# A change to a kernel

A Trainium2 kernel in Tile. Each change is traced through the code before it is run; then its result is given, and at the end why.

## The inputs

From the reference program:

~~~python
D_MODEL = 1024
BATCH = 1
SEQ = 2048
DEPTH = 2
HEAD_DIM = 64
N_HEADS_A = D_MODEL // HEAD_DIM
WIDTH_A = N_HEADS_A * HEAD_DIM
N_Q_HEADS_B = D_MODEL // HEAD_DIM
N_KV_HEADS_B = 4
GROUP_B = N_Q_HEADS_B // N_KV_HEADS_B
WIDTH_B = N_Q_HEADS_B * HEAD_DIM
KV_WIDTH_B = N_KV_HEADS_B * HEAD_DIM
WINDOW = 128
Q_BLOCK = 128
ROT_DIM = HEAD_DIM // 4
ROPE_THETA = 500000.0
EPS = 1e-6
N_A_LAYERS = DEPTH // 2
N_B_LAYERS = DEPTH - N_A_LAYERS
kernel_name = "yoco_fox_swa_sink_hybrid"
_drawn_inputs = setup_inputs
def setup_inputs(seed: int = 0) -> dict:
    key = jax.random.key(seed)
    ks = jax.random.split(key, 20)
    f32 = jnp.float32
    in_a = 3 * WIDTH_A + N_HEADS_A + WIDTH_A
    in_b = WIDTH_B + WIDTH_B
    return {
        "x": jax.random.normal(ks[0], (BATCH, SEQ, D_MODEL), f32),
        "positions": jnp.arange(SEQ, dtype=jnp.int32),
        "norm_a_g": 1.0 + 0.02 * jax.random.normal(ks[1], (N_A_LAYERS, D_MODEL), f32),
        "w_in_a": jax.random.normal(ks[2], (N_A_LAYERS, D_MODEL, in_a), f32) * D_MODEL ** -0.5,
        "b_forget": 3.0 + 0.1 * jax.random.normal(ks[3], (N_A_LAYERS, N_HEADS_A), f32),
        "qnorm_a_g": 1.0 + 0.02 * jax.random.normal(ks[4], (N_A_LAYERS, HEAD_DIM), f32),
        "knorm_a_g": 1.0 + 0.02 * jax.random.normal(ks[5], (N_A_LAYERS, HEAD_DIM), f32),
        "w_out_a": jax.random.normal(ks[6], (N_A_LAYERS, WIDTH_A, D_MODEL), f32) * WIDTH_A ** -0.5,
        "kv_norm_g": 1.0 + 0.02 * jax.random.normal(ks[7], (D_MODEL,), f32),
        "w_kv": jax.random.normal(ks[8], (D_MODEL, 2 * KV_WIDTH_B), f32) * D_MODEL ** -0.5,
        "knorm_b_g": 1.0 + 0.02 * jax.random.normal(ks[9], (HEAD_DIM,), f32),
        "norm_b_g": 1.0 + 0.02 * jax.random.normal(ks[10], (N_B_LAYERS, D_MODEL), f32),
        "w_in_b": jax.random.normal(ks[11], (N_B_LAYERS, D_MODEL, in_b), f32) * D_MODEL ** -0.5,
        "qnorm_b_g": 1.0 + 0.02 * jax.random.normal(ks[12], (N_B_LAYERS, HEAD_DIM), f32),
        "sinks": 0.5 * jax.random.normal(ks[13], (N_B_LAYERS, N_Q_HEADS_B), f32),
        "w_out_b": jax.random.normal(ks[14], (N_B_LAYERS, WIDTH_B, D_MODEL), f32) * WIDTH_B ** -0.5,
    }
def setup_inputs(seed=0):
    import zlib
    import numpy as np
    out = dict(_drawn_inputs(seed))
    spreads = {}
    factors = {'norm_a_g': 8.0,
     'b_forget': 4.541,
     'qnorm_a_g': 8.0,
     'knorm_a_g': 8.0,
     'kv_norm_g': 8.0,
     'knorm_b_g': 8.0,
     'norm_b_g': 8.0,
     'qnorm_b_g': 8.0,
     'sinks': 200.0}
    for name, (base, spread) in spreads.items():
        noise = np.random.default_rng([zlib.crc32(name.encode()), seed]).standard_normal(out[name].shape)
        drawn = base * np.exp(spread * noise) if base else spread * noise
        out[name] = __import__('jax').numpy.asarray(drawn.astype(out[name].dtype))
    for name, factor in factors.items():
        out[name] = (out[name] * factor).astype(out[name].dtype)
    return out
~~~

## The kernel

This version passes the check below. Parts that the changes do not touch are left out, as marked.

~~~python
import math
from contextlib import ExitStack
from functools import partial
from itertools import cycle
import numpy as np
import concourse.bass as bass
import concourse.tile as tile
from concourse import mybir
from concourse._compat import with_exitstack
F32 = mybir.dt.float32
F32R = mybir.dt.float32r
BF16 = mybir.dt.bfloat16
# ... lines 13 to 15 left out
AX = mybir.AxisListType
PSUM = bass.MemoryType.PSUM
DRAM = bass.MemoryType.DRAM
P = 128
S = 2048
D = 1024
NTB = S // P
NDT = D // P
H = 16
HD = 64
NKV = 4
G = H // NKV
CH = 512
NCH = S // CH
# ... lines 30 to 36 left out
LOAD_AT = 7
PREP_AT = (284, 293, 304, 309, 314)
RAW_AT = 302
KEPT = 4 * 3 * NDT
# ... lines 41 to 46 stand in the diff
REST_AT = 3
VECTORS_AT = 8
ANGLES_AT = 11
FORGET_AT = (1, 5, 8, 9, 10, 11)
T_LAG_B = 3
V_LAG_B = 4
O_LAG_B = 8
B_AHEAD = 6
FEED_1 = 0
FEED_2 = 6
SLOTS = dict(big=8, st=4, wr=2, wh=9, wl=9, sq=2, qn=3, rot=1, ro1=1, ro2=2)
BANKS = dict(b2=3, pa=1, pb=1)
BANKS_ATT = dict(sc=3, mx=1, pa=1, pb=1, ac=1)
def r_(ap):
    return ap.bitcast(F32R)
def f_(ap):
    return ap.bitcast(F32)
class Trunk:
    def __init__(self, ctx, tc, a, out):
        self.ctx, self.tc, self.nc, self.a, self.out = ctx, tc, tc.nc, a, out
        dr = ctx.enter_context(tc.tile_pool(name="dram", bufs=1, space=DRAM))
        self.d = {
            name: dr.tile(shape, F32, name=name, tag=name)
            for name, shape in (
                ("qa", [H, P, S]),
                ("ka", [H, P, S]),
                ("va", [H, S, P]),
                ("ca", [2, H, S]),
                ("ut", [NCH, 2, NDT, P, CH]),
                ("wg", [NDT, P, 4, 2, 2, P]),
                ("gt", [D, S]),
# ... lines 78 to 83 stand in the diff
                ("vb", [NKV, S, P]),
                ("gtb", [D, S]),
            )
        }
        self.const = ctx.enter_context(tc.tile_pool(name="const", bufs=1))
        self.mem = ctx.enter_context(tc.tile_pool(name="mem", bufs=1))
# ... lines 90 to 92 left out
    def sb(self, tag, shape, dt=F32, bufs=None):
        return self.mem.tile(shape, dt, name=tag, tag=tag, bufs=bufs or SLOTS[tag])
    def psum(self, banks):
# ... lines 96 to 98 left out
        if banks is not None:
            self.banks = banks
            self.acc_open = self.tc.tile_pool(
                name="acc", bufs=1, space=PSUM, reuse_waits="tile"
            )
            self.acc = self.acc_open.__enter__()
    def ps(self, tag, shape):
        return self.acc.tile(shape, F32, name=tag, tag=tag, bufs=self.banks[tag])
    def constants(self):
# ... lines 108 to 113 left out
        def tile_(name, shape, dt=F32):
            return cp.tile(shape, dt, name=name, tag=name)
        self.ones = tile_("ones", [P, P])
# ... lines 117 to 136 left out
        self.loads = []
# ... lines 138 to 149 left out
        def row(name, src, n):
            return vector(name, n, [(slice(0, P), src.to_broadcast([P, n]))])
        self.g_a = column("g_a", a["norm_a_g"][0], NDT)
        self.bf = row("bf", a["b_forget"], H)
# ... lines 154 to 156 left out
        self.g_kv = column("g_kv", a["kv_norm_g"], NDT)
# ... lines 158 to 165 left out
        for t, src in loads:
# ... lines 167 to 179 left out
        pi = self.sb("sq", [P, NTB], I32)
# ... lines 181 to 186 left out
        pf = self.sb("qn", [P, NTB])
# ... lines 188 to 191 left out
        ang, k = self.sb("qn", sh), self.sb("sq", sh)
# ... lines 193 to 213 left out
    def rotary(self, g):
        nc = self.nc
        t = self.sb("rot", [P, 2, NTB, ROT])
        C, T = t[:, 0], t[:, 1]
        def gb(lo):
            return g[:, lo : lo + 8].unsqueeze(1).to_broadcast([P, NTB, 8])
        nc.vector.tensor_tensor(C[:, :, :8], self.cs, gb(0), ALU.mult)
        nc.vector.tensor_tensor(C[:, :, 8:], self.cs, gb(8), ALU.mult)
        nc.vector.scalar_tensor_tensor(T[:, :, :8], self.sn, -1.0, gb(8), ALU.mult, ALU.mult)
        nc.vector.tensor_tensor(T[:, :, 8:], self.sn, gb(0), ALU.mult)
# ... lines 224 to 257 stand in the diff
    ):
        nc = self.nc
        hs, ls = [], []
        parts = [(c0, w, 0)] + ([(extra[0], extra[1], w)] if extra else [])
        tw = w + (extra[1] if extra else 0)
        for dt in dts:
            if ahead is not None:
                raws = ahead[:, dt // 2 * 2 : dt // 2 * 2 + 2, :]
            elif dt % 2 == 0:
                raws = self.sb(tag, [P, 2, CH])[:, :, :tw]
                for p0, n, o in parts:
                    nc.sync.dma_start(
                        out=raws[:, :, o : o + n],
                        in_=src[dt * P : (dt + 2) * P, p0 : p0 + n].rearrange(
                            "(k p) c -> p k c", p=P
                        ),
                    )
            raw = raws[:, dt % 2, :]
            if into is None:
                h = self.sb("wh", [P, CH], F32R)[:, :tw]
                lo = self.sb("wl", [P, CH], F32R)[:, :tw]
            else:
                h, lo = into(dt)
            if gain is None:
                nc.scalar.copy(h, raw)
                nc.vector.tensor_tensor(lo, raw, f_(h), ALU.subtract)
            else:
                g = gain[:, dt : dt + 1]
                nc.scalar.activation(h, raw, AF.Copy, scale=g)
                nc.vector.scalar_tensor_tensor(lo, raw, g, f_(h), ALU.mult, ALU.subtract)
            hs.append(h)
            ls.append(lo)
# ... lines 290 to 303 stand in the diff
            C, T = rope
            t1, t2 = self.sb("ro1", [P, nh, ROT]), self.sb("ro2", [P, nh, ROT])
            def bc(tab, lo, n):
                return tab[:, tb, lo : lo + n].unsqueeze(1).to_broadcast([P, nh, n])
            nc.vector.tensor_tensor(t1, qn[:, :, :ROT], bc(C, 0, ROT), ALU.mult)
            nc.gpsimd.tensor_tensor(t2[:, :, :8], qn[:, :, 8:16], bc(T, 0, 8), ALU.mult)
            nc.gpsimd.tensor_tensor(t2[:, :, 8:], qn[:, :, :8], bc(T, 8, 8), ALU.mult)
            nc.vector.tensor_tensor(qn[:, :, :ROT], t1, t2, ALU.add)
        return qn
    def qk_transpose(self, qn, nh, gain, stage, t0, tag):
        nc = self.nc
        np_ = nh // 2
        tps = self.ps(tag, [P, np_, P])
        qf = qn.rearrange("p h d -> p (h d)")
        for j in range(np_):
            self.flip(tps[:, j, :], qf[:, j * P : (j + 1) * P])
        hv, lv = (s[:, :, t0 : t0 + P] for s in stage)
        nc.scalar.activation(r_(hv), tps, AF.Copy, scale=gain)
        nc.vector.scalar_tensor_tensor(r_(lv), tps, gain, hv, ALU.mult, ALU.subtract)
    def qk_store(self, stage, dst, p0, np_, t0, w, hi_first):
        view = dst.rearrange("(p s) r t -> s r p t", s=2)
        for which, t in enumerate(stage):
            r0 = 0 if hi_first == (which == 0) else HD
            for s in range(2):
                self.nc.sync.dma_start(
# ... lines 329 to 341 stand in the diff
            nc.sync.dma_start(
                out=f_(row[:, j * P : (j + 1) * P]), in_=f_(m[:, j : j + 1]),
# ... lines 344 to 350 stand in the diff
            if ch not in uh:
                uh[ch] = self.sb("big", [P, NDT, CH], F32R)
                ul[ch] = self.sb("big", [P, NDT, CH], F32R)
            return (u[ch][:, :, t0 : t0 + P] for u in (uh, ul))
# ... lines 355 to 373 stand in the diff
            def load_raw(dt):
                g0 = groups[0]
                nc.sync.dma_start(
                    out=raw0[:, dt : dt + 2, :],
                    in_=g0["w"][dt * P : (dt + 2) * P, g0["c0"] : g0["c0"] + CH].rearrange(
# ... lines 379 to 381 left out
            norm(
                1,
                [partial(self.load_vectors, self.loads[:1])]
                + [partial(load_raw, dt) for dt in range(0, NDT, 2)],
# ... lines 386 to 395 left out
                stages[0] = tuple(self.sb("st", [P, np_, SW]) for _ in range(2))
# ... lines 397 to 402 left out
        if later is not None:
            wg, cg, gain, spill, wsplit = later
# ... lines 405 to 412 left out
            def split_w(dt):
                g = gain[:, dt : dt + 1]
                raw, hi, lo = (self.sb("st", [P, D]) for _ in range(3))
                nc.sync.dma_start(out=raw, in_=wg[dt * P : (dt + 1) * P, cg : cg + D])
                nc.scalar.activation(r_(hi), raw, AF.Copy, scale=g)
                nc.vector.scalar_tensor_tensor(r_(lo), raw, g, hi, ALU.mult, ALU.subtract)
# ... lines 419 to 423 left out
            jobs = [partial(split_w, dt) for dt in range(NDT)]
            jobs += [
                partial(spill_u, ch, k, c0)
                for ch in range(NCH) for k in range(2) for c0 in (0, NDT // 2)
            ]
        for gi, grp in enumerate(groups):
            x2 = grp.get("extra")
            n = grp["n"] + (x2[1] if x2 else 0)
            W = self.weights(
                grp["w"], grp["c0"], grp["n"], grp["gain"], x2, ahead=None if gi else raw0
            )
            if gi == 0:
                norm(2)
# ... lines 437 to 442 stand in the diff
                        ps = self.ps("b2", [P, CH])
                        for dt in range(NDT):
                            for i, (k, u) in enumerate(((0, uh), (0, ul), (1, uh))):
                                nc.tensor.matmul(
                                    ps, W[k][dt][:, ft * P : (ft + 1) * P], u[ch][:, dt, :],
                                    start=(dt == 0 and i == 0),
# ... lines 449 to 455 stand in the diff
                        )
                continue
            q, v = grp.get("qk"), grp.get("v")
            rope = self.rotary(q["rope"]) if q and "rope" in q else None
# ... lines 460 to 465 stand in the diff
                    forget.pop(0)()
                if gi and tb in JOBS_AT and jobs:
                    jobs.pop(0)()
                us = slice(tb % 4 * P, (tb % 4 + 1) * P)
                ps = self.ps("b2", [P, CH])
# ... lines 471 to 476 stand in the diff
                            start=(dt == 0 and i == 0), stop=(dt == NDT - 1 and i == 2),
                        )
                if len(late) > QK_LAG:
# ... lines 480 to 497 stand in the diff
            if grp.get("forget"):
                forget = self.forget(z)
        for job in forget:
            job()
    def forget(self, z):
        nc = self.nc
        sh = [P, NTB, H]
        t = self.sb("st", [P, 4, NTB, H])
# ... lines 506 to 510 left out
            both = self.ps("b2", [P, 2, NTB, H])
# ... lines 512 to 522 left out
        def rows(ch):
            sc = -float(HD) ** 0.5
            tr = self.ps(("pa", "pb")[ch % 2], [H, 4, P])
# ... lines 526 to 528 left out
            hl = self.sb("wr", [H, 2, CH])
# ... lines 530 to 538 left out
    def log_sigmoid(self, z, e, u, d, r):
# ... lines 540 to 549 left out
        nc.vector.scalar_tensor_tensor(r, z, 0.0, u, ALU.min, ALU.subtract)
    def attention_a(self, w_out, result):
        nc, d = self.nc, self.d
        kbt, qbt = self.sb("big", [P, 2, S], F32R), self.sb("big", [P, 2, S], F32R)
        for i in range(2):
            nc.gpsimd.memset(f_(kbt[64:67, i, :]), -1.0)
            nc.gpsimd.memset(f_(qbt[64:67, i, :]), 1.0)
        mask_m = self.sb("rot", [P, 1024], BF16)
        nc.gpsimd.memset(mask_m, 0.0)
        nc.gpsimd.affine_select(
            out=mask_m[:, -P:], in_=mask_m[:, -P:], pattern=[[-1, P]], compare_op=ALU.is_ge,
            fill=NEG, base=0, channel_multiplier=1,
# ... lines 562 to 567 stand in the diff
        per_head = len(steps) // H
        def load_max(h):
            kb, qb = kbt[:67, h % 2, :], qbt[:67, h % 2, :]
            heads[h] = [None, kb, None, qb, None, None]
            nc.sync.dma_start(out=f_(kb[:HD, :]), in_=d["ka"][h, HD:, :])
            nc.sync.dma_start(out=f_(kb[64:66, :]), in_=d["ca"][:, h, :])
            nc.sync.dma_start(out=f_(qb[:HD, :]), in_=d["qa"][h, :HD, :])
        def load_rest(h):
            kq = self.sb("big", [P, 2, S], F32R)
            nc.sync.dma_start(out=f_(kq[:, 0, :]), in_=d["ka"][h])
            nc.sync.dma_start(out=f_(kq[:, 1, :]), in_=d["qa"][h])
            if h % 2 == 0:
                v2 = self.sb("big", [P, 2, NTB, P], F32R)
# ... lines 581 to 586 left out
        def sums(u):
            h, ch = units[u]
            nc.vector.tensor_reduce(
                part[:, h % 2, ch, :], state[u][0].rearrange("p (b i) -> p b i", i=32),
                AX.X, ALU.add, apply_transpose=True,
            )
        def recips(h, c0=0, c1=NCH):
            nr = (c1 - c0) * NSB
            ps = self.ps("sc", [nr, 32])
            nc.tensor.matmul(
                ps, part[:, h % 2, c0:c1].rearrange("p c b -> p (c b)"), self.fold,
                start=True, stop=True,
# ... lines 599 to 604 stand in the diff
        def max_pieces(h, ch):
            kb, qb = heads[h][1], heads[h][3]
            parts = 1 if ch < 2 else 2
            tiles = {}
            def piece(j, part):
                if "m" not in tiles:
                    tiles["m"] = self.sb("m", [P, 4], F32R, bufs=3)
                    if parts == 2:
                        tiles["mt"] = self.sb("mt", [P, 4, 2], bufs=2)
                m, mt = tiles["m"], tiles.get("mt")
                i = ch * 4 + j
                w = (i + 1) * P // parts
# ... lines 617 to 643 left out
        def blocks(ch, p):
# ... lines 645 to 649 left out
        def scores(n, u, p):
            h, ch = units[u]
            ka, kb, qa, qb, v, _ = heads[h]
            bl = blocks(ch, p)
            diag, last = p >= 2 * ch, p > 2 * ch
            tiles = [self.ps("sc", [P, CH]) for _ in range(1 if last else 2)]
            tw = bl[1][3] + bl[1][2]
            pf = self.sb("st", [P, 1024])
# ... lines 658 to 694 left out
        def values(item):
# ... lines 696 to 699 left out
                state[u][1] = self.ps("pa", [P, CH])
            pv = state[u][1]
            last = p == 2 * ch + 1
            for n_, (k, q0, w, off) in enumerate(blocks(ch, p)):
                for i, src in enumerate((ph, pl)):
                    nc.tensor.matmul(
                        pv[:, q0 : q0 + w], v[:, k, :], src[:, off : off + w],
                        start=(p == 0 and n_ == 0 and i == 0),
                        stop=(last and n_ == 1 and i == 1),
                    )
            if last:
                state.pop(u)
                ov = self.sb("sq", [P, CH])
                nc.scalar.copy(ov, pv)
                rows, cols = slice(h * HD, (h + 1) * HD), slice(ch * CH, (ch + 1) * CH)
                nc.sync.dma_start(out=d["om"][rows, cols], in_=ov[:HD, :])
# ... lines 716 to 722 stand in the diff
                        nc.sync.dma_start(out=f_(us[dt][k]), in_=d["ut"][ch, k, dt])
                for ft in range(NDT):
                    ps = self.ps(gate_bank, [P, CH])
                    for dt in range(NDT):
                        if dt % 4 == 0:
                            w = self.sb(next(weight_slots), [P, 2, 2, 2, P], F32R)
                            nc.sync.dma_start(
                                out=f_(w), in_=d["wg"][ft, :, dt // 2 : dt // 2 + 2]
                            )
                        for i, (wk, uk) in enumerate(((0, 0), (0, 1), (1, 0))):
                            nc.tensor.matmul(
                                ps, w[:, dt // 2 % 2, wk, dt % 2, :], us[dt][uk],
                                start=(dt == 0 and i == 0), stop=(dt == NDT - 1 and i == 2),
                            )
# ... lines 737 to 743 stand in the diff
                    )
                    yield
        pieces, done, loaded = [], 0, 0
        def more_pieces(n):
            nonlocal loaded
            while len(pieces) < n and loaded < H:
                load_max(loaded)
                if loaded:
                    load_rest(loaded)
# ... lines 753 to 758 stand in the diff
            nonlocal done
            while done < min(target, len(pieces)):
                pieces[done]()
                done += 1
        for n in range(EARLY):
            yield
            if n == REST_AT:
                load_rest(0)
            ahead(n + 1)
# ... lines 768 to 774 stand in the diff
            k = len(ready)
            if k % 4 == 0:
                Y.append(self.y_tile())
            if k != 6:
                tiles = [self.sb(t, [P, CH]) for t in ("qn", "wh", "qn", "wl")]
            else:
                mc, gr = self.sb("st", [P, 2, CH]), self.sb("st", [P, 2, CH])
                tiles = [mc[:, 0], mc[:, 1], gr[:, 0], gr[:, 1]]
            self.gated_load(0, k, tiles)
            ready.append(tiles)
        def prepare():
            nonlocal prepared
# ... lines 787 to 797 stand in the diff
            h, ch = units[u]
            if n % per_head == LOAD_AT and h + 1 < H:
                more_pieces(len(pieces) + 1)
            target = per * (n + AHEAD + 1) // per_head + 1
            ahead(target - 1)
            pending.append(scores(n, u, p))
            ahead(target)
            if len(pending) > V_LAG:
                values(pending.pop(0))
            if p == 2 * ch + 1:
                if h == H - 1 and ch in (0, NCH - 1):
                    due.append((n + SUM_LAG, (h, ch and 1, ch + 1)))
# ... lines 810 to 815 left out
                raw = self.sb("big", [P, NDT, CH])
# ... lines 817 to 825 left out
        gate_bank, weight_slots = "sc", cycle(["st", "wr"])
# ... lines 827 to 829 left out
        for _, args in due:
# ... lines 831 to 837 left out
        result.append(self.half(w_out, 0, ahead=raw, between=between))
        for _ in filler:
            pass
    def half(self, w, i, tag="wr", **more):
        bigs = [self.sb("big", [P, 4, 2, CH], F32R) for _ in range(2)]
# ... lines 843 to 846 left out
    def gated_load(self, ch, p, tiles):
        nc, d = self.nc, self.d
        rows, cols = slice(p * P, (p + 1) * P), slice(ch * CH, (ch + 1) * CH)
# ... lines 850 to 853 left out
        for s in range(2):
            h = 2 * p + s
            nc.sync.dma_start(
                out=rb[s * HD : (s + 1) * HD, :],
                in_=d["rd"][h : h + 1, cols].to_broadcast([HD, CH]),
            )
    def gated(self, p, Y, tiles):
# ... lines 861 to 863 left out
        nc.gpsimd.tensor_tensor(m, m, c, ALU.add)
        nc.vector.tensor_tensor(m, m, rb, ALU.mult)
        nc.vector.tensor_tensor(m, m, g, ALU.mult)
        nc.scalar.copy(yh, m)
        nc.vector.tensor_tensor(yl, m, f_(yh), ALU.subtract)
    def y_tile(self):
        return self.sb("big", [P, 2, 4, CH], F32R)
    def out_a(self, w, res, dst, y, first, norm):
        nc = self.nc
        W = [first, self.half(w, 1, "st")]
        for ch in range(NCH):
            more = ch + 1 < NCH
            after, tiles = None, []
            if ch == 1:
                self.load_vectors(self.late)
            def load():
                mc, gr = self.sb("st", [P, 2, CH]), self.sb("wr", [P, 2, CH])
                tiles.append((mc[:, 0], mc[:, 1], gr[:, 0], gr[:, 1]))
                self.gated_load(ch + 1, len(tiles) - 1, tiles[-1])
            if more:
                after = [self.y_tile() for _ in range(2)]
                load()
            for nh in range(2):
                ns = slice(nh * CH, (nh + 1) * CH)
                for tb in range(4):
                    t0 = ch * CH + tb * P
                    ts_ = slice(tb * P, (tb + 1) * P)
                    xr = self.sb("qn", [P, CH])
                    nc.sync.dma_start(out=xr, in_=res[t0 : t0 + P, ns])
                    if more:
                        for p in (0, 1) if nh + tb == 0 else (nh * 4 + tb + 1,):
                            if len(tiles) < NDT:
                                load()
                            if p < NDT:
                                self.gated(p, after, tiles[p])
                    ps = self.ps("b2", [P, CH])
                    for p in range(NDT):
                        for i, (k, j) in enumerate(((0, 0), (0, 1), (1, 0))):
                            nc.tensor.matmul(
                                ps, y[p // 4][:, k, p % 4, ts_], W[nh][j][p],
                                start=(p == 0 and i == 0), stop=(p == NDT - 1 and i == 2),
                            )
                    nc.vector.tensor_tensor(xr, ps, xr, ALU.add)
                    nc.sync.dma_start(out=dst[t0 : t0 + P, ns], in_=xr)
                    if ch == NCH - 1 and tb % 2:
                        norm(2 * nh + tb // 2 + 1)
            y = after
    def attention_b(self, w_out, res, dst):
        nc, d = self.nc, self.d
        units = [(i, g) for i in range(NTB) for g in range(NKV)]
        N = len(units)
        blk, st = {}, {}
        def load(i):
            k0 = max(i - 1, 0) * P
            w = (i + 1) * P - k0
            ts_ = slice(i * P, (i + 1) * P)
            t = self.sb("big", [P, 4 * 1024], F32R)
            qa = t[:, : H * P].rearrange("p (h q) -> p h q", q=P)
            ka = t[:, H * P : H * P + NKV * 256].rearrange("p (g k) -> p g k", k=256)
            k2 = t[:, H * P + NKV * 256 :].rearrange("p (g k) -> p g k", k=256)
            kd = d["kb"][:, :, k0 : k0 + w]
            nc.sync.dma_start(out=f_(qa), in_=d["qb"][:, :, ts_].rearrange("h r t -> r h t"))
            nc.sync.dma_start(out=f_(ka[:, :, :w]), in_=kd.rearrange("g r t -> r g t"))
            nc.gpsimd.memset(f_(k2[:HD, :, :w]), 0.0)
            nc.sync.dma_start(
                out=f_(k2[HD:, :, :w]), in_=kd[:, :HD, :].rearrange("g r t -> r g t")
            )
            blk[i] = [ka, k2, qa, None, None, w]
        def load_v(i):
            ts_ = slice(i * P, (i + 1) * P)
            v = self.sb("qn", [P, NKV, P], F32R)
            nc.sync.dma_start(
                out=f_(v), in_=d["vb"][:, ts_, :].rearrange("g t e -> t g e")
            )
            g = msg[:, 2 + i % 2, :].rearrange("p (c t) -> p c t", t=P)
            nc.sync.dma_start(out=g, in_=d["gtb"][:, ts_].rearrange("(c p) t -> p c t", p=P))
            blk[i][3:5] = v, g
        def scores(u):
            i, g = units[u]
            ka, k2, qa, _, _, w = blk[i]
            ps = self.ps("b2", [P, G, 2 * P])
# ... lines 945 to 966 left out
            pf = self.sb("st", [P, G, 2 * P])
            for h in range(G):
                nc.scalar.activation(
                    pf[:, h, :w], ms[:, h, :w], AF.Exp, bias=nm[:, h : h + 1],
                    scale=HD**-0.5, accum_out=rs[:, h : h + 1],
# ... lines 972 to 982 left out
            ps = self.ps("b2", [P, 2, G, P])
# ... lines 984 to 993 left out
        def values(u):
# ... lines 995 to 997 left out
            pv = self.ps("pa", [P, G, P])
# ... lines 999 to 1006 left out
            t = self.sb("wr", [P, 8, P])
# ... lines 1008 to 1018 left out
        W = [None, self.half(w_out, 1)]
        msg, php, yt = self.sb("big", [P, 4, 1024]), None, None
# ... lines 1021 to 1023 left out
        def project():
            for i in range(NTB):
                rows = slice(i * P, (i + 1) * P)
                for nh in range(2) if i else (1, 0):
                    ns = slice(nh * CH, (nh + 1) * CH)
                    xr = self.sb("sq", [P, CH])
                    nc.sync.dma_start(out=xr, in_=res[rows, ns])
                    ps = self.ps("pb", [P, CH])
# ... lines 1032 to 1041 left out
        filler, fed, total = project(), 0, NTB * 2 * NDT * 3
# ... lines 1043 to 1052 left out
                php = self.sb("big", [P, 4, 1024], F32R)
            if n == V_LAG_B:
                yt = self.sb("big", [P, 2, 2, NDT, P], F32R)
# ... lines 1056 to 1074 left out
    def layer_a(self):
        a, d = self.a, self.d
        x, w = a["x"][0], a["w_in_a"][0]
        def group(c0, heads, extra=None, **parts):
            return dict(w=w, c0=c0, n=heads * HD, gain=self.g_a, extra=extra, **parts)
        def q_(h0, nh, c0=0):
            return dict(nh=nh, gain=self.g_qa, dst=d["qa"], p0=h0 // 2, hi_first=True, c0=c0)
        def k_(h0, nh):
            return dict(nh=nh, gain=self.g_ka, dst=d["ka"], p0=h0 // 2, hi_first=False, c0=0)
        def v_(h0, nh):
            return dict(c0=0, nh=nh, h0=h0, dst=d["va"])
        groups = [
            group(2 * D, 8, v=v_(0, 8)),
            group(D, 8, qk=k_(0, 8)),
            group(D + 8 * HD, 8, qk=k_(8, 8)),
            group(0, 6, (3 * D, H), qk=q_(0, 6), forget=True),
            group(6 * HD, 6, qk=q_(6, 6)),
            group(12 * HD, 4, qk=q_(12, 4)),
            group(2 * D + 8 * HD, 8, v=v_(8, 8)),
        ]
        w_out, result = a["w_out_a"][0], []
        steps = self.attention_a(w_out, result)
        def hook(tb, dt):
# ... lines 1098 to 1104 stand in the diff
        for _ in steps:
            pass
        self.psum(BANKS)
        normed = self.normer(d["h1"])
        self.out_a(w_out, x, d["h1"], result[:2], result[2], normed[0])
        return normed
    def layer_b(self, normed):
        a, d = self.a, self.d
        w = a["w_in_b"][0]
        groups = [
            dict(
                w=a["w_kv"], c0=0, n=CH, gain=self.g_kv,
                qk=dict(
                    nh=NKV, gain=self.g_kb, dst=d["kb"], p0=0, c0=0, hi_first=True,
                    rope=self.gk16,
                ),
                v=dict(c0=NKV * HD, nh=NKV, h0=0, dst=d["vb"]),
            )
        ]
        for hf in range(2):
            groups.append(
                dict(
                    w=w, c0=hf * CH, n=CH, gain=self.g_b,
                    qk=dict(
                        nh=8, gain=self.g_qb, dst=d["qb"], p0=hf * 4, c0=0, hi_first=False,
                        rope=self.gq16,
                    ),
                )
            )
        for hf in range(2):
            groups.append(
                dict(w=w, c0=D + hf * CH, n=CH, gain=self.g_b, gate=(hf * CH, d["gtb"]))
            )
        steps = self.attention_b(a["w_out_b"][0], d["h1"], self.out[0])
# ... lines 1139 to 1145 stand in the diff
def yoco_kernel(ctx: ExitStack, tc: tile.TileContext, a: dict, out: bass.AP):
    t = Trunk(ctx, tc, a, out)
    t.constants()
    t.layer_b(t.layer_a())
_INS = [
    "x", "positions", "norm_a_g", "w_in_a", "b_forget", "qnorm_a_g", "knorm_a_g", "w_out_a",
    "kv_norm_g", "w_kv", "knorm_b_g", "norm_b_g", "w_in_b", "qnorm_b_g", "sinks", "w_out_b",
]
def kernel(**inputs):
    import concourse.bacc as _bacc
# ... lines 1156 to 1162 stand in the diff
            f"in_{name}", v.shape, mybir.dt.from_np(v.dtype), kind="ExternalInput"
        ).ap()
    out = nc.dram_tensor("out_h", (1, S, D), F32, kind="ExternalOutput").ap()
# ... lines 1166 to 1169 left out
~~~

## The check

Each version is built for the chip and then run in the instruction-level simulator with its race detector on. The run must end, and the outputs must be finite and agree with the reference within bounds. A version can fail by a data race, a semaphore race, a deadlock, NaN or inf, wrong values, a read of memory that it has not written, or a refusal by the build. The simulator fills memory that was never written with NaN and refuses most reads of bytes that still belong to an earlier tile. Tile gives a tile its slot at its first write; tiles of one tag take their slots in the order in which the code first writes them, while other ready work may be reordered; a deadlock over slots is found when the kernel is built. The race detector takes semaphore waits and drains, with what follows from them, as order. Queue order serves between TensorE's matmuls and transposes, except in the row-tile case below; on another engine it does not order a compute instruction's write after an earlier compute instruction's read, whatever the distance. It also counts as data races, when nothing orders them, two engines on one PSUM bank and 32-partition quadrant, reads included; two matmuls from different row tiles of one tiling mode into one bank and quadrant; and two Pool instructions in which different Q7 cores both read or both write the same 16 partitions, the cores being counted from each operand's start partition. A wait on an engine's compute instruction covers its earlier compute instructions. Most reads of SBUF or PSUM bytes last written under another tensor's name are refused, padding included.

## Change 1, to the kernel above

~~~diff
--- before.py
+++ after.py
@@ -41,6 +41,8 @@
 NORM_AHEAD = 2
 LOADED_AHEAD = 3
 QK_LAG = 1
+FACTOR_AT = 4
+ROW_AT = 2
 JOBS_AT = (0, 3, 6, 9)
 MAX_AT = 5
 EARLY = 24
@@ -78,6 +80,7 @@
                 ("om", [D, S]),
                 ("oc", [D, S]),
                 ("rd", [H, S]),
+                ("rr", [2, S]),
                 ("h1", [S, D]),
                 ("qb", [H, P, S]),
                 ("kb", [NKV, P, S]),
@@ -224,34 +227,57 @@
         return C, T
     def flip(self, out, in_):
         return self.nc.tensor.transpose(out, in_, self.ident)
-    def rstd(self, sm, n, count):
-        nc = self.nc
-        ss, v, r, t = (sm[:, i, :n] for i in range(4))
+    def rstd(self, sm, n, count, ss=None, out=None):
+        nc = self.nc
+        ss_, v, r, t = (sm[:, i, :n] for i in range(4))
+        ss = ss_ if ss is None else ss
         nc.vector.tensor_scalar(v, ss, 1.0 / count, EPS, ALU.mult, ALU.add)
         nc.scalar.activation(t, v, AF.Sqrt)
         nc.vector.reciprocal(r, t)
         nc.vector.tensor_tensor(t, r, r, ALU.mult)
         nc.vector.scalar_tensor_tensor(t, t, -0.5, v, ALU.mult, ALU.mult)
-        nc.vector.scalar_tensor_tensor(r, t, 1.5, r, ALU.add, ALU.mult)
-        return r
-    def norm(self, src, tb, junk):
-        nc = self.nc
+        out = r if out is None else out
+        nc.vector.scalar_tensor_tensor(out, t, 1.5, r, ALU.add, ALU.mult)
+        return out
+    def load_block(self, src, tb):
         xt = self.sb(("st", "wr")[tb % 2], [P, D])
-        nc.sync.dma_start(out=xt, in_=src[tb * P : (tb + 1) * P, :])
-        sm = self.sb("sm", [P, 4, 8], bufs=4)
-        nc.scalar.activation(
-            junk, xt.rearrange("p (c t) -> p c t", t=P), AF.Square, accum_out=sm[:, 0, :1]
+        nc_src = src[tb] if len(src.shape) == 4 else src[tb * P : (tb + 1) * P, :]
+        self.nc.sync.dma_start(
+            out=xt.rearrange("p (c t) -> p c t", t=P) if len(src.shape) == 4 else xt, in_=nc_src
         )
-        r = self.rstd(sm, 1, D)
-        nc.vector.tensor_scalar(xt, xt, r, None, ALU.mult)
         return xt
-    def norm_transpose(self, xt, uh, ul):
-        nc = self.nc
-        ps = self.ps("b2", [P, NDT, P])
-        for dt in range(NDT):
-            self.flip(ps[:, dt, :], xt[:, dt * P : (dt + 1) * P])
-        nc.scalar.copy(uh, ps)
-        nc.vector.tensor_tensor(ul, ps, f_(uh), ALU.subtract)
+    def split_block(self, xt, turned, uh, ul):
+        nc = self.nc
+        if turned:
+            u = xt.rearrange("p (c t) -> p c t", t=P)
+        else:
+            u = self.ps("b2", [P, NDT, P])
+            for dt in range(NDT):
+                self.flip(u[:, dt, :], xt[:, dt * P : (dt + 1) * P])
+        nc.scalar.copy(uh, u)
+        nc.vector.tensor_tensor(ul, u, f_(uh), ALU.subtract)
+    def block_rstd(self, xt, turned, tb, out):
+        nc = self.nc
+        sm = self.sb("sm", [P, 4, 8], bufs=3)
+        if not turned:
+            nc.scalar.activation(xt, xt, AF.Square, accum_out=sm[:, 0, :1])
+            self.rstd(sm, 1, D, out=out)
+            return
+        nc.scalar.activation(xt, xt, AF.Square)
+        sums = self.sb("ro2", [P, P])
+        nc.vector.tensor_reduce(sums, xt.rearrange("p (c t) -> p t c", t=P), AX.X, ALU.add)
+        ps = self.ps(("pa", "pb")[tb % 2], [P, 1])
+        self.tc.keep_in_program_order(
+            nc.tensor.matmul(ps, sums, self.ones[:, :1], start=True, stop=True)
+        )
+        self.rstd(sm, 1, D, ss=ps, out=out)
+    def rstd_row(self, r, i):
+        nc = self.nc
+        ps = self.ps("pa", [NTB, P])
+        self.tc.keep_in_program_order(self.flip(ps, r))
+        row = self.sb("ro1", [NTB, P])
+        nc.vector.tensor_copy(row, ps)
+        nc.sync.dma_start(out=self.d["rr"][i].rearrange("(b t) -> b t", t=P), in_=row)
     def weights(
         self, src, c0, w, gain=None, extra=None, into=None, ahead=None, tag="wr", between=None,
         dts=range(NDT),
@@ -290,14 +316,15 @@
             if between is not None and dt % 2:
                 between(dt // 2)
         return hs, ls
-    def qk_norm(self, ps, nh, tb, rope):
+    def qk_norm(self, ps, nh, tb, rope, r0):
         nc = self.nc
         pv = ps.rearrange("p (h d) -> p h d", d=HD)
         sq = self.sb("sq", [P, nh, HD])
-        nc.scalar.activation(sq, pv, AF.Square)
-        sm = self.sb("sm", [P, 4, 8], bufs=4)
+        nc.scalar.activation(sq, pv, AF.Square, scale=r0)
+        sm = self.sb("sm", [P, 4, 8], bufs=3)
         nc.vector.tensor_reduce(sm[:, 0, :nh], sq, AX.X, ALU.add)
         r = self.rstd(sm, nh, HD)
+        nc.vector.tensor_scalar(r, r, r0, None, ALU.mult)
         qn = self.sb("qn", [P, nh, HD])
         nc.vector.tensor_tensor(qn, pv, r.unsqueeze(2).to_broadcast([P, nh, HD]), ALU.mult)
         if rope is not None:
@@ -329,13 +356,22 @@
                     out=view[s, r0 : r0 + HD, p0 : p0 + np_, t0 : t0 + w],
                     in_=t[s * HD : (s + 1) * HD],
                 )
-    def v_tile(self, ps, nh, dst):
+    def v_tile(self, ps, nh, dst, r0):
         nc = self.nc
         st = self.sb("sq" if nh <= 4 else "st", [P, nh, P])
         pv = ps.rearrange("p (h d) -> p h d", d=HD)
-        nc.scalar.copy(r_(st[:, :, :HD]), pv)
-        nc.vector.tensor_tensor(r_(st[:, :, HD:]), pv, st[:, :, :HD], ALU.subtract)
+        nc.scalar.activation(r_(st[:, :, :HD]), pv, AF.Copy, scale=r0)
+        nc.vector.scalar_tensor_tensor(
+            r_(st[:, :, HD:]), pv, r0, st[:, :, :HD], ALU.mult, ALU.subtract
+        )
         nc.sync.dma_start(out=dst, in_=st)
+    def factor_rows(self, i, ch):
+        rows = self.sb("qn", [P, CH])
+        self.nc.sync.dma_start(
+            out=rows,
+            in_=self.d["rr"][i : i + 1, ch * CH : (ch + 1) * CH].to_broadcast([P, CH]),
+        )
+        return rows
     def to_row(self, m, row):
         nc = self.nc
         for j in range(4):
@@ -344,7 +380,9 @@
                 allow_slow_non_contiguous=True,
             )
     def normer(self, src):
-        uh, ul, ready = {}, {}, []
+        turned = len(src.shape) == 4
+        uh, ul, ready, blocks = {}, {}, [], {}
+        factors = self.sb("r", [P, NTB], bufs=1)
         done = [0, 0]
         def parts(tb):
             ch, t0 = divmod(tb * P, CH)
@@ -355,19 +393,21 @@
         def upto(n, loads=()):
             while done[1] < min(n, NTB):
                 while done[0] < min(done[1] + LOADED_AHEAD, NTB):
-                    _, junk = parts(done[0])
-                    ready.append(self.norm(src, done[0], junk))
+                    ready.append(self.load_block(src, done[0]))
                     done[0] += 1
-                    if done[0] > 1:
-                        for load in loads:
-                            load()
-                        loads = ()
-                self.norm_transpose(ready.pop(0), *parts(done[1]))
+                    for load in loads:
+                        load()
+                    loads = ()
+                tb = done[1]
+                blocks[tb] = ready.pop(0)
+                self.split_block(blocks[tb], turned, *parts(tb))
                 done[1] += 1
-        return upto, uh, ul
-    def projections(self, normed, groups, later=None, pre=None, hook=None):
+        def factor(tb):
+            self.block_rstd(blocks.pop(tb), turned, tb, factors[:, tb : tb + 1])
+        return upto, factor, uh, ul, factors
+    def projections(self, normed, groups, row, later=None, pre=None, hook=None):
         nc, tc = self.nc, self.tc
-        norm, uh, ul = normed
+        norm, factor, uh, ul, factors = normed
         raw0 = None
         if pre is not None:
             raw0 = self.sb("big", [P, NDT, CH])
@@ -437,6 +477,7 @@
             if "gate" in grp:
                 f0, dst = grp["gate"]
                 for ch in range(NCH):
+                    rows = self.factor_rows(row, ch)
                     for ft in range(CH // P):
                         if hook is not None and gi == len(groups) - 1:
                             hook(ch * (CH // P) + ft)
@@ -449,7 +490,8 @@
                                     stop=(dt == NDT - 1 and i == 2),
                                 )
                         sg = self.sb("st", [P, CH])
-                        nc.scalar.activation(sg, ps, AF.Silu)
+                        nc.vector.tensor_tensor(sg, ps, rows, ALU.mult)
+                        nc.scalar.activation(sg, sg, AF.Silu)
                         fr = f0 + ft * P
                         nc.sync.dma_start(
                             out=dst[fr : fr + P, ch * CH : (ch + 1) * CH], in_=sg
@@ -460,6 +502,9 @@
             late = []
             for tb in range(NTB):
                 norm(tb + NORM_AHEAD)
+                if gi == 1 and tb == ROW_AT:
+                    self.rstd_row(factors, row)
+                r0 = factors[:, tb : tb + 1]
                 if gi == 0 and pre is not None and tb in pre:
                     pre[tb]()
                 if tb in FORGET_AT and forget:
@@ -471,6 +516,8 @@
                 for dt in range(NDT):
                     if hook is not None and gi == len(groups) - 1:
                         hook(tb, dt)
+                    if gi == 0 and dt == FACTOR_AT:
+                        factor(tb)
                     for i, (u, k) in enumerate(((uh, 0), (uh, 1), (ul, 0))):
                         nc.tensor.matmul(
                             ps[:, :n], u[tb // 4][:, dt, us], W[k][dt],
@@ -480,18 +527,23 @@
                     late.pop(0)()
                 if q is not None:
                     c0 = q["c0"]
-                    qn = self.qk_norm(ps[:, c0 : c0 + q["nh"] * HD], q["nh"], tb, rope)
+                    qn = self.qk_norm(
+                        ps[:, c0 : c0 + q["nh"] * HD], q["nh"], tb, rope, r0
+                    )
                     late.append(partial(finish, q, qn, tb))
                 if grp.get("forget"):
                     if z is None:
                         z = self.sb("rot", [P, NTB, H])
-                    nc.vector.tensor_tensor(z[:, tb, :], ps[:, n - H : n], self.bf, ALU.add)
+                    nc.vector.scalar_tensor_tensor(
+                        z[:, tb, :], ps[:, n - H : n], r0, self.bf, ALU.mult, ALU.add
+                    )
                 if v is not None:
                     self.v_tile(
                         ps[:, v["c0"] : v["c0"] + v["nh"] * HD], v["nh"],
                         v["dst"][v["h0"] : v["h0"] + v["nh"], tb * P : (tb + 1) * P, :].rearrange(
                             "h t e -> t h e"
                         ),
+                        r0,
                     )
             for job in late:
                 job()
@@ -562,6 +614,7 @@
         )
         NSB = CH // 32
         part = self.sb("part", [P, 2, NCH, NSB], bufs=1)
+        factors = self.sb("ro1", [NCH * NSB, 2, 32])
         heads, state = {}, {}
         units = [(h, ch) for h in range(H) for ch in range(NCH)]
         steps = [(u, p) for u, (h, ch) in enumerate(units) for p in range(2 * ch + 2)]
@@ -599,6 +652,7 @@
             )
             rc = self.sb("sq", [nr, 32])
             nc.vector.reciprocal(rc, ps)
+            nc.vector.tensor_tensor(rc, rc, factors[:nr, 1 if c0 else 0], ALU.mult)
             nc.sync.dma_start(
                 out=d["rd"][h, c0 * CH : c1 * CH].rearrange("(b i) -> b i", i=32), in_=rc
             )
@@ -716,7 +770,7 @@
                 nc.sync.dma_start(out=d["oc"][rows, cols], in_=ov[HD:, :])
         def gate():
             for ch in range(NCH):
-                us = []
+                rows, us = self.factor_rows(0, ch), []
                 for dt in range(NDT):
                     us.append([self.sb(t, [P, CH], F32R) for t in ("wh", "wl")])
                     for k in range(2):
@@ -737,7 +791,8 @@
                             if dt < NDT - 1 or i < 2:
                                 yield
                     g = self.sb("sq", [P, CH])
-                    nc.scalar.activation(g, ps, AF.Tanh, scale=0.5)
+                    nc.vector.tensor_tensor(g, ps, rows, ALU.mult)
+                    nc.scalar.activation(g, g, AF.Tanh, scale=0.5)
                     nc.vector.scalar_tensor_tensor(g, g, 1.0, ps, ALU.add, ALU.mult)
                     nc.sync.dma_start(
                         out=d["gt"][ft * P : (ft + 1) * P, ch * CH : (ch + 1) * CH], in_=g
@@ -753,6 +808,11 @@
                 for ch in range(NCH):
                     pieces.extend(max_pieces(loaded, ch))
                 loaded += 1
+        for c in range(2):
+            nc.sync.dma_start(
+                out=factors[: (NCH - c) * NSB, c],
+                in_=d["rr"][0, c * CH :].rearrange("(b i) -> b i", i=32),
+            )
         more_pieces(1)
         per = len(pieces)
         def ahead(target):
@@ -768,7 +828,7 @@
         yield
         pht, plt = self.sb("big", [P, 4, 1024], F32R), self.sb("big", [P, 4, 1024], F32R)
         filler, fed, total = gate(), 0, NCH * NDT * NDT * 3
-        gate_bank, weight_slots = "pb", cycle(["wr"])
+        gate_bank, weight_slots, rest = "pb", cycle(["wr"]), False
         ready, prepared = [], 0
         Y = result
         def prepare_load():
@@ -787,11 +847,15 @@
             self.gated(prepared, Y, ready[prepared])
             prepared += 1
         def feed(n, pause=False):
-            nonlocal fed
+            nonlocal fed, rest
+            if pause and rest:
+                rest = False
+                return
             while fed < min(total, n):
                 next(filler, None)
                 fed += 1
                 if pause and fed % (3 * NDT) == 0:
+                    rest = True
                     break
         pending, due = [], []
         for n, (u, p) in enumerate(steps):
@@ -1098,7 +1162,7 @@
             if (tb, dt) == (MAX_AT, 0) or tb >= MAX_AT + 3 and dt in (1, 4, 6):
                 next(steps)
         self.projections(
-            self.normer(x), groups, (w, 3 * D + H, self.g_a, d["ut"], d["wg"]),
+            self.normer(a["x_t"]), groups, 0, (w, 3 * D + H, self.g_a, d["ut"], d["wg"]),
             {VECTORS_AT: self.vectors, ANGLES_AT: self.angles}, hook,
         )
         self.psum(BANKS_ATT)
@@ -1139,7 +1203,7 @@
         def hook(n):
             if n == NTB - 8 or n >= NTB - B_AHEAD:
                 next(steps)
-        self.projections(normed, groups, hook=hook)
+        self.projections(normed, groups, 1, hook=hook)
         for _ in steps:
             pass
 @with_exitstack
@@ -1156,7 +1220,9 @@
     from concourse.bass_utils import run_bass_kernel_spmd as _run
     nc = _bacc.Bacc("TRN2", target_bir_lowering=False, num_devices=1)
     arrays, a = {}, {}
-    for name in _INS:
+    x = np.asarray(inputs["x"]).reshape(NTB, P, NDT, P)
+    inputs["x_t"] = x.transpose(0, 3, 2, 1)
+    for name in _INS + ["x_t"]:
         v = np.ascontiguousarray(inputs[name])
         arrays[f"in_{name}"] = v
         a[name] = nc.dram_tensor(
~~~

### Trace

1. The diff, hunk by hunk.
- Constants: `FACTOR_AT = 4`, `ROW_AT = 2`.
- DRAM tensor `rr` [2, S].
- `rstd` gains `ss` and `out`. `norm` and `norm_transpose` become `load_block`, `split_block`, `block_rstd` and `rstd_row` (tags st, wr, sm, ro1, ro2; banks b2, pa, pb).
- `qk_norm` takes `r0`; its `sm` goes from 4 to 3 buffers.
- `v_tile` scales by `r0`; `factor_rows` uses tag qn.
- `normer`: unnormalised blocks are kept in `blocks` until `factor(tb)`; tile `r` [P, NTB].
- `projections`: `factor(tb)` at dt 4 of group 0, `rstd_row` in group 1, gates multiply by `rows`.
- `attention_a`: `factors` in ro1, multiplied into `rc`; gate rows; `feed` gains `rest`.
- `layer_a` uses `a["x_t"]`; `layer_b` passes row 1; the host adds `x_t`.

2. Host layout. `x` reshaped to [tb, t, c, d] and transposed (0, 3, 2, 1) becomes [tb, d, c, t]. `src[tb]` is [P, NDT, P] with channels on partitions, which is what `split_block` copies to `uh` directly. The reduction "p (c t) -> p t c" sums over c, and the matmul `sums.T @ ones[:, :1]` gives [token, 1]. That is the sum of squares per token, so the shapes agree.

3. Does the algebra survive moving the factor? For q and k, `sq` is Square of r0·pv, and the resulting r is multiplied by r0 before it meets pv. That equals norming r0·pv. For v, `scale=r0` and the subtraction use the same r0. For forget, ps·r0 + bf. For the layer B gate, `sg = ps * rows`, then Silu. All consistent.

4. The attention gate ends in `scalar_tensor_tensor(g, g, 1.0, ps, ALU.add, ALU.mult)` with raw `ps`, which lacks one factor r(t). `recips` supplies it: `rc` is multiplied by `factors[:nr, 1 if c0 else 0]`. Row b, column i is token 32b+i for slot 0, and 512+32b+i for slot 1. Calls with c0=0 use up to 64 rows of slot 0. The last head's second call (1, 4) has nr=48 and reads slot 1, of which exactly 48 rows are loaded. `gated` multiplies m by rb and g, so the factor enters once.

5. Who writes `rr[0]` before it is read? `rstd_row(factors, 0)` runs in group 1 at tb 2. Group 0 has then written columns 0 to 15. `attention_a` is first advanced by the hook in the last group, so its load comes later on the same DRAM tile, and Tile tracks that. The ro1 slot is single: `row` is released after its DMA, then `factors` takes it, and layer B's rope tile comes after the last `recips`. No cycle there.

6. Operand legality. `ss=ps` is one PSUM input of a `tensor_scalar`. `tensor_tensor(g, ps, rows)` has one PSUM input and one SBUF input. The Trainium skill, page PSUM, allows VectorE one PSUM tensor input. The scalars `r0` are fp32 [P, 1]. The matmul into [P, 1] and the transpose into [16, 128] fit one bank. These are legal.

7. Block lifetime in layer A. A block formerly ended at its transpose; now it ends at `block_rstd`. `load_block` uses `("st", "wr")[tb % 2]` with wr=2 slots. Before the loop, norm(2) has loaded blocks 0 to 3: wr holds 1 and 3. At tb=1, norm(3) loads block 4 into st. At tb=2, norm(4) loads block 5 into wr, and `factor(1)` was already written at tb=1, so block 1's slot is released by earlier code. At tb=13, norm(15) asks for nothing beyond block 15. Two wr slots suffice here, with none to spare.

8. Does layer B keep the same pace? Its first norms are issued in `out_a`, by `norm(2 * nh + tb // 2 + 1)` when ch is 3 and tb is odd. The values are: nh=0 gives 1 and 2; nh=1 gives 3 and 4. `out_a` receives only `normed[0]`, which is `upto`; nothing there calls `factor`.
- upto(1): loads 0, 1, 2; splits 0.
- upto(2): loads 3; splits 1.
- upto(3): loads 4; splits 2.
- upto(4): done[1]=3, so it loads up to `done[1] + LOADED_AHEAD` = 6, that is block 5; splits 3.

Blocks 1 and 3 occupy both wr slots, still waiting in `blocks` for their factor. Block 5 is a third wr tile. Its DMA must wait for the release of block 1, whose last access is the in-place `activation(xt, xt, AF.Square, accum_out=sm[:, 0, :1])` of `factor(1)`.

9. Can `factor(1)` be scheduled ahead to free it? Taken alone it needs only block 1, `factors` and an `sm` tile, and other ready work may be reordered. So the waiting load is not yet a deadlock. The question is what must come before its `sm`.

10. The `sm` order in layer B group 0, which has `qk`: `factor(0)` (tb 0, dt 4), then `qk_norm` of tb 0, then `factor(1)` (tb 1, dt 4). Tiles of one tag are first written in code order, so `factor(1)`'s accumulator write follows the `tensor_reduce(sm[:, 0, :nh], sq, ...)` of tb 0. That reduce needs `sq` from the `ps` of tb 0, hence all matmuls of tb 0, hence `W`.

11. Where does `W` come from? `pre` is None in layer B, so `raw0 = None` and `ahead` is None. `weights` then takes `raws = self.sb(tag, [P, 2, CH])` with the default tag "wr". These four tiles are written after block 5 in code order. So the first weight DMA waits for block 5 to obtain a wr slot.

12. The circle: weight raw (wr) waits for block 5 (wr); block 5 waits for block 1's release; that waits for `factor(1)`; its `sm` waits for `qk_norm(0)`; that waits for the matmuls of tb 0; those wait for the weight raw. Nothing in it depends on timing. Could block 3 free a slot instead? Its release is `factor(3)`, later still in the `sm` order. The third `sm` buffer gives space, but not order.

13. Remaining places, briefly. In st, layer B holds blocks 0, 2 and 4 of four slots, which fits. `feed` with `rest` skips one paused call and only delays filler; the trailing `for _ in filler` drains it. Effects in the omitted lines are not judged; `factor` is a new name, so no unchanged omitted line calls it.

14. Weighing: values, operands and DRAM order come out right. The slot cycle at the start of layer B is on every schedule that keeps tag order, and the build meets it before any simulation. The forecast is a deadlock over wr and sm slots, found when the kernel is built.

Verdict before the run: it deadlocks (chance of passing: 4 in 100).

### Result

The version deadlocked.

~~~text
DeadlockException: Deadlock detected!
Tile rot_17639 (needed by I-17640, InstTensorTensor from kernel.py::223) is waiting for a slot of tag 'rot' (without tag= or offset=, a tile's tag is its name) of pool 'mem' (bufs=1); all of that tag's slots are held by rot_16412.
Tile wr_16359 (needed by I-16360, InstDMACopy from kernel.py::245) is waiting for a slot of tag 'wr' (without tag= or offset=, a tile's tag is its name) of pool 'mem' (bufs=2); all of that tag's slots are held by wr_16142, wr_16217.
If the tiles on a line above must be live at the same time, raise bufs= for their tag or give some of them another tag.
  line 1232, in kernel: with tile.TileContext(nc) as tc:
~~~

## Trying a fix

Steps 8 to 12 found it: wr_16142 and wr_16217 are blocks 1 and 3, and wr_16359 is block 5, wanted by the DMA I-16360. The rot line is downstream. Factors 0 to 3 must precede layer B's weights; a third wr slot would cost space.

~~~diff
--- before.py
+++ after.py
@@ -404,5 +404,6 @@
                 done[1] += 1
         def factor(tb):
-            self.block_rstd(blocks.pop(tb), turned, tb, factors[:, tb : tb + 1])
+            if tb in blocks:
+                self.block_rstd(blocks.pop(tb), turned, tb, factors[:, tb : tb + 1])
         return upto, factor, uh, ul, factors
     def projections(self, normed, groups, row, later=None, pre=None, hook=None):
@@ -933,5 +934,5 @@
     def y_tile(self):
         return self.sb("big", [P, 2, 4, CH], F32R)
-    def out_a(self, w, res, dst, y, first, norm):
+    def out_a(self, w, res, dst, y, first, norm, factor):
         nc = self.nc
         W = [first, self.half(w, 1, "st")]
@@ -971,5 +972,7 @@
                     nc.sync.dma_start(out=dst[t0 : t0 + P, ns], in_=xr)
                     if ch == NCH - 1 and tb % 2:
-                        norm(2 * nh + tb // 2 + 1)
+                        b = 2 * nh + tb // 2
+                        norm(b + 1)
+                        factor(b)
             y = after
     def attention_b(self, w_out, res, dst):
@@ -1171,5 +1174,5 @@
         self.psum(BANKS)
         normed = self.normer(d["h1"])
-        self.out_a(w_out, x, d["h1"], result[:2], result[2], normed[0])
+        self.out_a(w_out, x, d["h1"], result[:2], result[2], normed[0], normed[1])
         return normed
     def layer_b(self, normed):
~~~

Block 1 now ends before block 5 is loaded, and block 3 before the weights, so block 5 leaves them one wr slot. From block 4 on, `factor(tb)` precedes the load of block tb + 4, so two wr slots suffice. In st, two blocks and two stage tiles make four, if the left-out stage code keeps one pair live. Repeated calls of `factor` do nothing. A qn shortage around `rows`, or a race hidden by the build failure, remains possible. Chance of passing: 77 in 100.

The patched version passed the check.

The run confirms that taking factors 0 to 3 in `out_a` ends the cycle; the patched version was not run on a chip. It cures the fault and gives up `FACTOR_AT` for those four blocks of layer B only; the other twelve keep it. The `st` count in the forecast rested on left-out stage code, and the run shows only that the whole passes. The feared `qn` shortage and hidden race did not appear. Two remarks in the try need correction. Of blocks 0 to 3 only 1 and 3 hold `wr` slots, so the cycle calls only for factors 1 and 3 to be free of the wait on the weights, not for all four. A third `wr` slot alone would not have ended the cycle: blocks 1, 3 and 5 would hold all three, and the raw tiles of `W` would still wait.

## Why change 1 failed

Tiles of one tag are first written in code order, so a tile that waits for a slot holds back every later tile of its tag. Later code may still free the slot if it can run ahead; there is a deadlock when that code depends on the waiting tile or on a tile held back behind it, and no other slot of the tag can come free. Here `factor(1)` depends, through the order of `sm`, on `W`, whose raw tiles come after block 5 in `wr`. The rule comes from the stated Tile behaviour; the message gives the holders. Before the change, `norm` took the factor at load and `norm_transpose` was a block's last reader, so every block that `out_a` split was also released there.

On a chip. The build stops while the instructions are being ordered, so no program exists and nothing reaches a chip.

The trace in hindsight. Steps 8 to 12 decided it. Step 14 is wrong to speak of a deadlock over `sm` slots: the message names no `sm` tile, and `sm` gives only the order, which is read from the code. Recounted: `upto` 1 to 4 loads 0 to 2, then 3, 4 and 5; the raw tiles of `W` are 8 / 2 = 4. The first run stopped in the build, so it left the algebra and `rr` checks of steps 2 to 5 untested; the patched version keeps those lines and passed. It also keeps `sm` at 3 buffers and `wr` at 2, so neither count had to change. Step 13 left the omitted lines unjudged. No second fault was named.

To carry over. When a change moves a tile's last reader to a later function, list every caller that loads such tiles without calling it, then follow what that reader needs through the slot order of its own tags.
